# A change to a kernel

A Trainium2 kernel in Tile. Each change is traced through the code before it is run; then its result is given, and at the end why.

## The inputs

From the reference program:

~~~python
D_MODEL = 2048
BATCH = 1
SEQ = 256
DEPTH = 1
D_MIX = D_MODEL
RET_HEADS = 8
RET_DK = 128
RET_DV = 128
RET_QK_WIDTH = RET_HEADS * RET_DK
RET_WIDTH = RET_HEADS * RET_DV
RET_CHUNK = 128
SWA_HEADS = 16
SWA_KV_HEADS = 2
SWA_HEAD_DIM = 64
SWA_WIDTH = SWA_HEADS * SWA_HEAD_DIM
SWA_KV_WIDTH = SWA_KV_HEADS * SWA_HEAD_DIM
WINDOW = 128
MEM_LEN = 256
XA_HEADS = 4
XA_HEAD_DIM = D_MODEL // XA_HEADS
D_FF = 5632
ROPE_THETA = 10000.0
EPS = 1e-6
IN_SIZES = [RET_QK_WIDTH, RET_QK_WIDTH, RET_WIDTH, RET_WIDTH, SWA_WIDTH, SWA_KV_WIDTH, SWA_KV_WIDTH]
IN_COLS = sum(IN_SIZES)
IN_SPLITS = [int(v) for v in np.cumsum(IN_SIZES)[:-1]]
kernel_name = "hymba_retention_swa_macaron_block"
_drawn_inputs = setup_inputs
def setup_inputs(seed: int = 0) -> dict:
    key = jax.random.key(seed)
    ks = jax.random.split(key, 24)
    f32 = jnp.float32
    L, D = DEPTH, D_MODEL
    def w(k, shape, fan_in):
        return jax.random.normal(k, shape, f32) * (fan_in ** -0.5)
    def gain(k, shape):
        return 1.0 + 0.02 * jax.random.normal(k, shape, f32)
    return {
        "x": jax.random.normal(ks[0], (BATCH, SEQ, D), f32),
        "mem": jax.random.normal(ks[1], (BATCH, MEM_LEN, D), f32),
        "ffn1_norm": gain(ks[2], (L, D)),
        "ffn1_w_gate": w(ks[3], (L, D, D_FF), D),
        "ffn1_w_up": w(ks[4], (L, D, D_FF), D),
        "ffn1_w_down": w(ks[5], (L, D_FF, D), D_FF),
        "mix_norm": gain(ks[6], (L, D)),
        "w_in": w(ks[7], (L, D, IN_COLS), D),
        "ret_gn_gain": gain(ks[8], (L, RET_WIDTH)),
        "swa_sinks": 0.5 * jax.random.normal(ks[9], (L, SWA_HEADS), f32),
        "w_out": w(ks[10], (L, D_MIX, D), D_MIX),
        "xa_norm": gain(ks[11], (L, D)),
        "mem_norm": gain(ks[12], (L, D)),
        "xa_wq": w(ks[13], (L, D, D), D),
        "xa_wkv": w(ks[14], (L, D, 2 * D), D),
        "xa_wo": w(ks[15], (L, D, D), D),
        "ffn2_norm": gain(ks[16], (L, D)),
        "ffn2_w_gate": w(ks[17], (L, D, D_FF), D),
        "ffn2_w_up": w(ks[18], (L, D, D_FF), D),
        "ffn2_w_down": w(ks[19], (L, D_FF, D), D_FF),
        "final_norm": gain(ks[20], (D,)),
    }
def setup_inputs(seed=0):
    import zlib
    import numpy as np
    out = dict(_drawn_inputs(seed))
    spreads = {}
    factors = {'ffn1_norm': 5.414,
     'mix_norm': 3.41,
     'ret_gn_gain': 7.801,
     'swa_sinks': 62.656,
     'xa_norm': 8.0,
     'mem_norm': 8.0,
     'ffn2_norm': 7.964,
     'final_norm': 8.242}
    for name, (base, spread) in spreads.items():
        noise = np.random.default_rng([zlib.crc32(name.encode()), seed]).standard_normal(out[name].shape)
        drawn = base * np.exp(spread * noise) if base else spread * noise
        out[name] = __import__('jax').numpy.asarray(drawn.astype(out[name].dtype))
    for name, factor in factors.items():
        out[name] = (out[name] * factor).astype(out[name].dtype)
    return out
~~~

## The kernel

This version passes the check below.

~~~python
import math
from contextlib import ExitStack
import numpy as np
import concourse.bass as bass
import concourse.tile as tile
from concourse import mybir
from concourse.masks import make_identity
from concourse._compat import with_exitstack
F32 = mybir.dt.float32
F32R = mybir.dt.float32r
AF = mybir.ActivationFunctionType
ALU = mybir.AluOpType
AX = mybir.AxisListType
P = 128
S = 256
D = 2048
DFF = 5632
KD = D // P
RH = 8
SH = 16
EPS = 1e-6
NEG = -3.0e38
C_COSR, C_SINR, C_COSS, C_SINS, C_MASK, C_END = 0, 256, 512, 640, 768, 1024
G_FFN1, G_MIX, G_XA, G_MEM, G_FFN2, G_GN = 0, 16, 32, 48, 64, 80
LOOKAHEAD = 3
TAIL = 4
WARM = 12
FIRST = 8
SWA_EVERY = 5
@with_exitstack
def decoder_block(ctx: ExitStack, tc: tile.TileContext, a: dict, out: bass.AP):
    nc = tc.nc
    const = ctx.enter_context(tc.tile_pool(name="const", bufs=1))
    wpool = ctx.enter_context(tc.tile_pool(name="wpool", bufs=4))
    work = ctx.enter_context(tc.tile_pool(name="work", bufs=1))
    small = ctx.enter_context(tc.tile_pool(name="small", bufs=8))
    ps_acc = ctx.enter_context(tc.tile_pool(name="ps_acc", bufs=2, space=bass.MemoryType.PSUM))
    ps_tmp = ctx.enter_context(tc.tile_pool(name="ps_tmp", bufs=4, space=bass.MemoryType.PSUM))
    uid = [0]
    def nm(s):
        uid[0] += 1
        return f"{s}_{uid[0]}"
    def blk(dt=F32R):
        return work.tile([P, 4, 2, S], dt, tag="blk", name=nm("blk"), bufs=13)
    def t2k(dt=F32):
        return work.tile([P, 512], dt, tag="t2k", name=nm("t2k"), bufs=10)
    def tmp_ps(dt=F32):
        return ps_tmp.tile([P, 512], dt, tag="tmp", name=nm("tmp"))
    def sm(n, tag="sm"):
        return small.tile([P, n], F32, tag=tag, name=nm(tag))
    def copy(dst, src, **kw):
        return nc.scalar.activation(dst, src, AF.Copy, **kw)
    def halves(hi, lo, src):
        copy(hi, src)
        nc.vector.tensor_tensor(lo, src, hi, ALU.subtract)
    hT = [const.tile([P, 4, S], F32, tag=f"h{b}", name=f"h{b}") for b in range(4)]
    gains = const.tile([P, 88], F32, tag="gains", name="gains")
    ident = const.tile([P, P], F32, tag="ident", name="ident")
    identr = const.tile([P, P], F32R, tag="identr", name="identr")
    ctab = const.tile([P, C_END], F32, tag="ctab", name="ctab")
    sinks = const.tile([P, SH], F32, tag="sinks", name="sinks")
    mhalf = const.tile([P, 4], F32, tag="mhalf", name="mhalf")
    nc.scalar.dma_start(gains, a["gains"])
    make_identity(nc, ident)
    nc.vector.memset(mhalf, -0.5)
    nc.vector.tensor_copy(identr, ident)
    ones = const.tile([P, P], F32, tag="ones", name="ones")
    nc.vector.memset(ones, 1.0)
    warm = tmp_ps()
    for _ in range(WARM):
        nc.tensor.matmul(warm[:, :P], ident, ident, start=True, stop=True)
    st = {}
    units = []
    tasks = []
    clock = [0]
    def later(delay, fn):
        tasks.append((clock[0] + delay, len(tasks), fn))
    def when(ready, delay, fn):
        def attempt():
            if ready():
                fn()
            else:
                later(1, attempt)
        later(delay, attempt)
    def run_due():
        while True:
            due = [x for x in tasks if x[0] <= clock[0]]
            if not due:
                return
            x = min(due, key=lambda x: (x[0], x[1]))
            tasks.remove(x)
            x[2]()
    def run_until(ready):
        while not ready():
            x = min(tasks, key=lambda x: (x[0], x[1]))
            tasks.remove(x)
            x[2]()
    class Unit:
        def __init__(self, w, index, n, lhs, done, blocks, turned=False, per_half=False):
            self.w, self.n, self.lhs, self.done = w[index], n, lhs, done
            self.blocks, self.turned, self.per_half = list(blocks), turned, per_half
            units.append(self)
        def steps(self):
            per = 1024 // self.n
            out = [
                (self, b, range(i * per, (i + 1) * per), b * (4 // per) + i)
                for b in self.blocks
                for i in range(4 // per)
            ]
            return [x + (i == 0, i == len(out) - 1) for i, x in enumerate(out)]
    def load(w, piece, count):
        wf = wpool.tile([P, 2, 1024], F32, tag="wf", name=nm("wf"), bufs=3)
        nc.sync.dma_start(wf[:, :count, :], w[piece : piece + count].rearrange("c p n -> p c n"))
        return [wf[:, i, :] for i in range(count)]
    def split(wf, n, parts):
        wh, wl = (wpool.tile([P, 1024], F32R, tag=x, name=nm(x)) for x in ("wh", "wl"))
        for i in range(parts):
            cs = slice(i * 1024 // parts, (i + 1) * 1024 // parts)
            halves(wh[:, cs], wl[:, cs], wf[:, cs])
        return [x.rearrange("p (k n) -> p k n", n=n) for x in (wh, wl)]
    def pin():
        prev = {}
        for ins in nc.cur_bb.bb.instructions:
            if ins.engine in prev:
                tc.add_manual_dep(
                    ins, prev[ins.engine].name,
                    mybir.DependencyInfo(mybir.DependencyClass.NoSync, mybir.DependencyReason.DATA),
                    reason="program order",
                )
            prev[ins.engine] = ins
    def run_stream():
        steps = [x for u in units for x in u.steps()]
        steps[:FIRST] = [x for y in zip(steps[: FIRST // 2], steps[FIRST // 2 : FIRST]) for x in y]
        loaded = []
        for i in range(0, FIRST, 2):
            wf = wpool.tile([P, 2, 1024], F32, tag="wf", name=nm("wf"), bufs=3)
            cuts = (0, 512, 1024) if i == 0 else (0, 1024)
            for lo, hi in zip(cuts, cuts[1:]):
                load_x(i // 2, lo // S, hi // S)
                nc.sync.dma_start(wf[:, 0, lo:hi], steps[i][0].w[steps[i][3], :, lo:hi])
            nc.sync.dma_start(wf[:, 1, :], steps[i + 1][0].w[steps[i + 1][3]])
            loaded.extend(wf[:, j, :] for j in range(2))
        ready = {}
        nxt = [0]
        def prepare(upto):
            while nxt[0] < min(upto, len(steps)):
                at = nxt[0]
                if at == len(loaded):
                    u, piece = steps[at][0], steps[at][3]
                    two = at + 1 < len(steps) and steps[at + 1][0] is u and steps[at + 1][3] == piece + 1
                    loaded.extend(load(u.w, piece, 1 + two))
                ready[at] = split(loaded[at], steps[at][0].n, 2 if at == 0 else 1)
                nxt[0] += 1
        def by_tokens(u, acc, x, wh, wl, ks, t, first, last):
            ts = slice(t * P, (t + 1) * P)
            o = acc[:, t, : u.n]
            for i, k in enumerate(ks):
                three(
                    o, x[:, k, 0, ts], x[:, k, 1, ts], wh[:, i, :], wl[:, i, :],
                    first and i == 0, last and i == len(ks) - 1,
                )
        wide_first = [True]
        def by_weights(acc, x, wh, wl, first, last):
            wide = first or (wide_first[0] and not last)
            wide_first[0] = not wide
            def main_pass(closing):
                for k in range(4):
                    for f in range(2):
                        nc.tensor.matmul(
                            acc[:, f, :], wh[:, k, f * P : (f + 1) * P], x[:, k, :, :],
                            start=first and k == 0, stop=closing and k == 3,
                        )
            def low_pass():
                for k in range(4):
                    for f in range(2):
                        nc.tensor.matmul(
                            acc[:, f, :S], wl[:, k, f * P : (f + 1) * P], x[:, k, 0, :], start=False, stop=False
                        )
            if wide:
                main_pass(False)
                low_pass()
            else:
                low_pass()
                main_pass(last)
        held = []
        for at, (u, b, ks, _, first, last) in enumerate(steps):
            if at < FIRST:
                prepare(at + 1)
                run_due()
                prepare(at + 2)
            else:
                run_due()
                if at == FIRST:
                    pin()
                prepare(at + 1 + LOOKAHEAD)
            run_until(lambda: b in u.lhs)
            x = u.lhs[b]
            if first:
                u.acc = [ps_acc.tile([P, 2, 512], F32, tag="acc", name=nm("acc"))] * 2
                if u.per_half:
                    u.acc[1] = ps_acc.tile([P, 2, 512], F32, tag="acc", name=nm("acc"))
            wh, wl = ready.pop(at)
            if u.turned:
                by_weights(u.acc[0], x, wh, wl, first, last)
            else:
                for t in range(2):
                    y = (u, u.acc[t], x, wh, wl, ks, t, first, last)
                    if u.per_half and t == 1 and at >= len(steps) - TAIL:
                        held.append(y)
                    else:
                        by_tokens(*y)
            clock[0] += 1
            if last:
                if u.per_half:
                    u.done(u.acc[0], 0)
                    for y in held:
                        by_tokens(*y)
                    u.done(u.acc[1], 1)
                else:
                    u.done(u.acc[0])
        run_until(lambda: not tasks)
    def turn(src):
        tp = [tmp_ps() for _ in range(2)]
        for kk in range(4):
            for t in range(2):
                nc.tensor.transpose(
                    tp[kk // 2][:, (kk % 2) * S + t * P : (kk % 2) * S + (t + 1) * P], src(t, kk), ident
                )
        return tp
    def split_turned(tp, gcol):
        x = blk()
        for b in range(2):
            v = tp[b].rearrange("p (k s) -> p k s", k=2)
            if gcol is None:
                ks = slice(2 * b, 2 * b + 2)
                halves(x[:, ks, 0, :], x[:, ks, 1, :], v)
            else:
                gained(x[:, 2 * b : 2 * b + 2], v, gcol + 2 * b)
        return x
    def gained(x, v, gcol):
        for k in range(v.shape[1]):
            g = gains[:, gcol + k : gcol + k + 1]
            copy(x[:, k, 0, :], v[:, k, :], scale=g)
            nc.vector.scalar_tensor_tensor(x[:, k, 1, :], v[:, k, :], g, x[:, k, 0, :], ALU.mult, ALU.subtract)
    class Norm:
        def __init__(self, gcol, name):
            self.gcol = gcol
            self.blocks = {}
            self.rs = const.tile([P, 2], F32, tag=name, name=name)
            self.sums = self.rows = None
            self.left = 4
        def block(self, b, src):
            x = blk()
            k = 0
            for v in src:
                gained(x[:, k : k + v.shape[1]], v, self.gcol + 4 * b + k)
                k += v.shape[1]
            self.blocks[b] = x
        def stat(self, src):
            for v in src:
                for k in range(0, v.shape[1], 2):
                    y = t2k()
                    nc.scalar.activation(y.rearrange("p (k s) -> p k s", k=2), v[:, k : k + 2, :], AF.Square)
                    if self.sums is None:
                        self.sums = y
                    else:
                        nc.vector.tensor_tensor(self.sums, self.sums, y, ALU.add)
            self.left -= 1
            if self.left == 0:
                later(3, self.finish)
        def finish(self):
            tp = tmp_ps()
            for t in range(2):
                for i in range(2):
                    at = i * S + t * P
                    nc.tensor.matmul(
                        tp[:, t : t + 1], self.sums[:, at : at + P], ones[:, :1], start=i == 0, stop=i == 1
                    )
            ms = sm(2, "ms")
            nc.vector.tensor_scalar(ms, tp[:, :2], 1.0 / D, EPS, ALU.mult, ALU.add)
            nc.gpsimd.tensor_tensor(self.rs, ms, mhalf[:, :2], ALU.pow)
            later(3, self.spread)
        def spread(self):
            tp = tmp_ps()
            for t in range(2):
                rep = t2k()[:, :P]
                nc.vector.tensor_scalar(rep, ones, self.rs[:, t : t + 1], None, ALU.mult)
                nc.tensor.transpose(tp[:, t * P : (t + 1) * P], rep, ident)
            self.rows = work.tile([P, S], F32, tag="rows", name=nm("rows"), bufs=2)
            copy(self.rows, tp[:, :S])
        def scale(self, t):
            return self.rs[:, t : t + 1]
        def scale_turned(self, x):
            run_until(lambda: self.rows is not None)
            r = self.rows.rearrange("p (o s) -> p o s", o=1).broadcast_to([P, 2, S])
            nc.vector.tensor_tensor(x, x, r, ALU.mult)
    def total(acc):
        x = t2k().rearrange("p (f s) -> p f s", f=2)
        copy(x, acc[:, :, S:])
        nc.vector.tensor_tensor(x, acc[:, :, :S], x, ALU.add)
        return x
    def three(o, ah, al, bh, bl, start, stop):
        nc.tensor.matmul(o, ah, bh, start=start, stop=False)
        nc.tensor.matmul(o, ah, bl, start=False, stop=False)
        nc.tensor.matmul(o, al, bh, start=False, stop=stop)
    def add_to_h(j, acc, factor):
        v = hT[j // 2][:, 2 * (j % 2) : 2 * (j % 2) + 2, :]
        x = t2k().rearrange("p (f s) -> p f s", f=2)
        copy(x, acc[:, :, S:], scale=factor)
        nc.vector.tensor_tensor(v, v, x, ALU.add)
        nc.vector.scalar_tensor_tensor(v, acc[:, :, :S], factor, v, ALU.mult, ALU.add)
    def to_h(w, lhs, factor, blocks, norm=None, then=None):
        def done(acc, j):
            add_to_h(j, acc, factor)
            if norm is not None and j % 2 == 1:
                norm.block(j // 2, [hT[j // 2]])
                norm.stat([hT[j // 2]])
            if then is not None:
                then(j)
        for j in range(8):
            Unit(w, j, 256, lhs, lambda acc, j=j: done(acc, j), blocks, turned=True)
    def ffn(norm, w_gate, w_up, down):
        gated = {}
        made = {}
        acts = {}
        def gate_done(b, f):
            def done(acc):
                s = total(acc)
                def finish():
                    norm.scale_turned(s)
                    nc.scalar.activation(s, s, AF.Silu)
                    gated[b, f] = s
                when(lambda: norm.rows is not None, 1, finish)
            return done
        def up_done(b, f):
            def done(acc):
                s = total(acc)
                def finish():
                    norm.scale_turned(s)
                    nc.vector.tensor_tensor(s, s, gated.pop((b, f)), ALU.mult)
                    if f == 0:
                        made[b] = blk()
                    fs = slice(2 * f, 2 * f + 2)
                    halves(made[b][:, fs, 0, :], made[b][:, fs, 1, :], s)
                    if f == 1:
                        acts[b] = made[b]
                when(lambda: (b, f) in gated, 1, finish)
            return done
        for g, fbs in enumerate((range(0, 6), range(6, 11))):
            for b in fbs:
                for f in range(2):
                    Unit(w_gate, 2 * b + f, 256, norm.blocks, gate_done(b, f), range(4), turned=True)
                    Unit(w_up, 2 * b + f, 256, norm.blocks, up_done(b, f), range(4), turned=True)
            down(g, acts, fbs)
    n1 = Norm(G_FFN1, "n1")
    for b in range(4):
        later(2 * b, lambda b=b: n1.block(b, [hT[b]]))
        later(FIRST + b, lambda b=b: n1.stat([hT[b]]))
    def load_x(b, lo, hi):
        nc.sync.dma_start(hT[b][:, lo:hi, :], a["x"][b * P : (b + 1) * P, lo:hi, :])
    def load_tables():
        nc.sync.dma_start(ctab, a["ctab"])
        nc.sync.dma_start(sinks, a["sinks"])
    later(24, load_tables)
    nmix = Norm(G_MIX, "nmix")
    def near_mix(j):
        if j == 2:
            st["dmat"] = blk(F32).rearrange("p k c s -> p (k c) s")
            nc.sync.dma_start(st["dmat"], a["dmat"].rearrange("p (n s) -> p n s", n=RH))
    def ffn1_down(g, acts, fbs):
        if g == 0:
            to_h(a["ffn1_w_down"], acts, 0.5, fbs)
        else:
            to_h(a["ffn1_w_down"], acts, 0.5, fbs, nmix, near_mix)
    ffn(n1, a["ffn1_w_gate"], a["ffn1_w_up"], ffn1_down)
    mixT = {}
    def rope(x, t, nh, dst):
        c, s1, s2 = (
            ctab[:, at + t * 64 : at + t * 64 + w].rearrange("p (o d) -> p o d", o=1).broadcast_to([P, nh, w])
            for at, w in ((C_COSS, 64), (C_SINS, 32), (C_SINS + 32, 32))
        )
        r = t2k()[:, : nh * 64].rearrange("p (n d) -> p n d", n=nh)
        nc.vector.tensor_tensor(r[:, :, :32], x[:, :, 32:], s1, ALU.mult)
        nc.vector.tensor_tensor(r[:, :, 32:], x[:, :, :32], s2, ALU.mult)
        nc.vector.tensor_tensor(x, x, c, ALU.mult)
        nc.vector.tensor_tensor(dst, x, r, ALU.add)
    def scaled(acc, t, n, norm):
        x = t2k()
        copy(x[:, :n], acc[:, t, :n], scale=norm.scale(t))
        return x
    def skv_done(acc):
        box = blk().rearrange("p k c s -> p (k c s)")
        st["k"] = box[:, :1024].rearrange("p (g c s) -> p g c s", g=2, c=2)
        st["v"] = box[:, 1024:1536].rearrange("p (t c d) -> p t c d", t=2, c=2)
        kd = []
        for t in range(2):
            x = scaled(acc, t, 256, nmix)
            halves(st["v"][:, t, 0, :], st["v"][:, t, 1, :], x[:, P:S])
            r = t2k()[:, :S].rearrange("p (g c d) -> p g c d", g=2, c=2)
            rope(x[:, :P].rearrange("p (g d) -> p g d", g=2), t, 2, r[:, :, 0, :])
            nc.vector.tensor_copy(r[:, :, 1, :], r[:, :, 0, :])
            kd.append(r)
        def turned():
            tp = tmp_ps()
            for g in range(2):
                for t in range(2):
                    nc.tensor.transpose(
                        tp[:, g * S + t * P : g * S + (t + 1) * P], kd[t][:, g, :, :].rearrange("p c d -> p (c d)"),
                        ident,
                    )
            halves(st["k"][:, :, 0, :], st["k"][:, :, 1, :], tp.rearrange("p (g s) -> p g s", g=2))
        later(4, turned)
    def swa_group(g, t, heads, q, probs):
        nh = len(heads)
        nkey = (t + 1) * P
        per = S // nkey
        s = t2k()
        sv3 = s.rearrange("p (n k) -> p n k", n=nh)
        mask = ctab[:, C_MASK + S - nkey : C_MASK + S].rearrange("p (o k) -> p o k", o=1).broadcast_to([P, per, nkey])
        for b in range(2):
            ps = tmp_ps().rearrange("p (n c k) -> p n c k", n=per, c=2)
            for n in range(per):
                nc.tensor.matmul(
                    ps[:, n, :, :], q[:, heads[b * per + n], t * P : (t + 1) * P], st["k"][:, g, :, :nkey],
                    start=True, stop=True,
                )
            sb = sv3[:, b * per : (b + 1) * per, :]
            nc.vector.scalar_tensor_tensor(sb, ps[:, :, 0, :], 64 ** -0.5, mask, ALU.mult, ALU.add)
            nc.vector.scalar_tensor_tensor(sb, ps[:, :, 1, :], 64 ** -0.5, sb, ALU.mult, ALU.add)
        h0 = g * 8 + heads[0]
        sk = sinks[:, h0 : h0 + nh]
        m, nmx, den, es = (sm(4, x)[:, :nh] for x in ("m", "nmx", "den", "es"))
        nc.vector.tensor_reduce(m, sv3, AX.X, ALU.max)
        nc.vector.tensor_tensor(m, m, sk, ALU.max)
        nc.vector.tensor_scalar(nmx, m, -1.0, None, ALU.mult)
        nc.vector.tensor_tensor(es, sk, m, ALU.subtract)
        for n in range(nh):
            nc.scalar.activation(sv3[:, n, :], sv3[:, n, :], AF.Exp, bias=nmx[:, n : n + 1], accum_out=den[:, n : n + 1])
        nc.scalar.activation(es, es, AF.Exp)
        nc.vector.tensor_tensor(den, den, es, ALU.add)
        nc.vector.reciprocal(den, den)
        nc.vector.tensor_tensor(
            sv3, sv3, den.rearrange("p (n o) -> p n o", o=1).broadcast_to([P, nh, nkey]), ALU.mult
        )
        def second():
            tp = tmp_ps()
            for n in range(4):
                nc.tensor.transpose(tp[:, n * P : (n + 1) * P], s[:, n * P : (n + 1) * P], ident)
            tv = tp.rearrange("p (n b s) -> p n b s", n=nh, b=t + 1)
            if not probs:
                if t == 0:
                    probs.append([t2k(F32R).rearrange("p (n s) -> p n s", n=4) for _ in range(2)])
                else:
                    x = blk().rearrange("p k c s -> p k (c s)").rearrange("p k (n s) -> p k n s", n=4)
                    probs.extend([x[:, 2 * kb, :, :], x[:, 2 * kb + 1, :, :]] for kb in range(2))
            ns = slice(heads[0] % 4, heads[0] % 4 + nh)
            for kb in range(t + 1):
                hi, lo = probs[kb]
                halves(hi[:, ns, :], lo[:, ns, :], tv[:, :, kb, :])
            if ns.stop == 4:
                later(3, lambda: swa_values(g, t, heads[-1] // 4, probs))
        later(5, second)
    def swa_values(g, t, u, probs):
        o = tmp_ps()
        for odd in range(2):
            od = o[:64, odd * S : (odd + 1) * S]
            for kb in range(t + 1):
                ph, pl = (x[:, odd::2, :] for x in probs[kb])
                vh, vl = (st["v"][:, kb, c, g * 64 : (g + 1) * 64] for c in range(2))
                three(od, vh, vl, ph, pl, kb == 0, kb == t)
        x = st["swa"][g][:, 2 * u : 2 * u + 2, :, t * P : (t + 1) * P]
        for odd in range(2):
            rows = slice(odd * 64, odd * 64 + 64)
            halves(x[rows, :, 0, :], x[rows, :, 1, :], o[:64, odd * S : (odd + 1) * S].rearrange("p (k s) -> p k s", k=2))
        st["swa_left"] -= 1
        if st["swa_left"] == 0:
            mixT[2], mixT[3] = st["swa"]
    def sq_done(g):
        def done(acc):
            if g == 0:
                st["swa"] = [blk() for _ in range(2)]
                st["swa_left"] = 8
            z = blk().rearrange("p k c s -> p (k c s)").rearrange("p (t n c d) -> p t n c d", t=2, n=8, c=2)
            q = blk().rearrange("p k c s -> p (k c) s")
            for t in range(2):
                x = scaled(acc, t, 512, nmix)
                r = t2k().rearrange("p (n d) -> p n d", n=8)
                rope(x.rearrange("p (n d) -> p n d", n=8), t, 8, r)
                halves(z[:, t, :, 0, :], z[:, t, :, 1, :], r)
            def turned(b):
                for n in (4 * b, 4 * b + 2):
                    tp = tmp_ps(F32R)
                    for i in range(2):
                        for t in range(2):
                            nc.tensor.transpose(
                                tp[:, i * S + t * P : i * S + (t + 1) * P],
                                z[:, t, n + i, :, :].rearrange("p c d -> p (c d)"), identr,
                            )
                    copy(q[:, n : n + 2, :], tp.rearrange("p (n s) -> p n s", n=2))
                probs = []
                for t, heads, p in (
                    (0, range(4 * b, 4 * b + 4), []),
                    (1, range(4 * b, 4 * b + 2), probs),
                    (1, range(4 * b + 2, 4 * b + 4), probs),
                ):
                    st["swa_at"] = max(st.get("swa_at", 0) + SWA_EVERY, clock[0] + 1)
                    later(st["swa_at"] - clock[0], lambda t=t, heads=tuple(heads), p=p: swa_group(g, t, heads, q, p))
            later(5, lambda: turned(0))
            later(6, lambda: turned(1))
        return done
    def rqk_done(g, which, f):
        def done(acc):
            x = total(acc)
            def finish():
                if "rot" not in st:
                    st["rot"] = ctab[:, C_COSR : C_COSR + 512].rearrange("p (c s) -> p c s", c=2)
                    nmix.scale_turned(st["rot"])
                if which == 0 and f == 0:
                    st["qk"] = blk(F32)
                qk = st["qk"]
                cos, sin = (
                    st["rot"][:, c, :].rearrange("p (o s) -> p o s", o=1).broadcast_to([P, 2, S]) for c in range(2)
                )
                r = t2k().rearrange("p (f s) -> p f s", f=2)
                nc.vector.tensor_tensor(r[:64], x[64:], sin[64:], ALU.mult)
                nc.vector.tensor_tensor(r[64:], x[:64], sin[:64], ALU.mult)
                nc.vector.tensor_tensor(x, x, cos, ALU.mult)
                nc.vector.tensor_tensor(qk[:, 2 * f : 2 * f + 2, which, :], x, r, ALU.add)
                if which == 1:
                    for i in (2 * f, 2 * f + 1):
                        later(2 + i % 2, lambda i=i: ret_scores(g, i, qk))
            later(1, finish)
        return done
    def ret_scores(g, i, qk):
        ps = tmp_ps()
        nc.tensor.matmul(ps[:, :S], qk[:, i, 1, :P], qk[:, i, 0, :], start=True, stop=True)
        nc.tensor.matmul(ps[:, S : S + P], qk[:, i, 1, P:], qk[:, i, 0, P:], start=True, stop=True)
        sT = t2k()
        dm = st["dmat"][:, g * 4 + i, :]
        nc.vector.tensor_tensor(sT[:, :S], ps[:, :S], dm, ALU.mult)
        nc.vector.tensor_tensor(sT[:, S : S + P], ps[:, S : S + P], dm[:, :P], ALU.mult)
        st["sT", g, i] = sT
    def rv_done(g):
        def done(acc):
            v = [scaled(acc, t, 512, nmix) for t in range(2)]
            st["ret"] = v
            def half(t):
                o = tmp_ps()
                for i in range(4):
                    sT = st["sT", g, i]
                    cols = slice(i * P, (i + 1) * P)
                    if t == 0:
                        nc.tensor.matmul(o[:, cols], sT[:, :P], v[0][:, cols], start=True, stop=True)
                    else:
                        nc.tensor.matmul(o[:, cols], sT[:, P:S], v[0][:, cols], start=True, stop=False)
                        nc.tensor.matmul(o[:, cols], sT[:, S : S + P], v[1][:, cols], start=False, stop=True)
                mv = sm(8, "mv")
                rs = sm(4, "gnr")
                ve = sm(4, "gnv")
                for i in range(4):
                    bs = sm(6, "bs")
                    nc.vector.bn_stats(bs, o[:, i * P : (i + 1) * P])
                    nc.vector.bn_aggr(mv[:, 2 * i : 2 * i + 2], bs)
                mv3 = mv.rearrange("p (n c) -> p n c", c=2)
                nc.vector.tensor_scalar(ve, mv3[:, :, 1], EPS, None, ALU.add)
                nc.gpsimd.tensor_tensor(rs, ve, mhalf, ALU.pow)
                for i in range(4):
                    cols = slice(i * P, (i + 1) * P)
                    nc.vector.tensor_scalar(
                        v[t][:, cols], o[:, cols], mv[:, 2 * i : 2 * i + 1], rs[:, i : i + 1],
                        ALU.subtract, ALU.mult,
                    )
            later(2, lambda: half(1))
            later(3, lambda: half(0))
        return done
    def rg_done(g):
        def done(acc):
            ret = st["ret"]
            for t in range(2):
                sg = t2k()
                nc.scalar.activation(sg, acc[:, t, :], AF.Silu, scale=nmix.scale(t))
                nc.vector.tensor_tensor(ret[t], ret[t], sg, ALU.mult)
            def turned():
                tp = turn(lambda t, kk: ret[t][:, kk * P : (kk + 1) * P])
                mixT[g] = split_turned(tp, G_GN + 4 * g)
            later(3, turned)
        return done
    Unit(a["w_in_skv"], 0, 256, nmix.blocks, skv_done, range(4))
    for g in range(2):
        Unit(a["w_in_sq"], g, 512, nmix.blocks, sq_done(g), range(4))
    for g in range(2):
        for which in range(2):
            for f in range(2):
                Unit(
                    a["w_in_rqk"], which * 4 + g * 2 + f, 256, nmix.blocks, rqk_done(g, which, f), range(4), turned=True
                )
        Unit(a["w_in_rvg"], g, 512, nmix.blocks, rv_done(g), range(4))
        Unit(a["w_in_rvg"], 2 + g, 512, nmix.blocks, rg_done(g), range(4))
    nxa = Norm(G_XA, "nxa")
    nmem = Norm(G_MEM, "nmem")
    keys, vals, xo = {}, {}, {}
    def mem_block(b):
        m = [t2k().rearrange("p (k s) -> p k s", k=2) for _ in range(2)]
        for i in range(2):
            nc.sync.dma_start(m[i], a["mem"][b * P : (b + 1) * P, 2 * i : 2 * i + 2, :])
        def made():
            nmem.block(b, m)
            nmem.stat(m)
        later(3, made)
    def out_done(j):
        if j % 2 == 1:
            nxa.stat([hT[j // 2]])
        if j == 1:
            for b in range(4):
                later(1 + 4 * b, lambda b=b: mem_block(b))
    to_h(a["w_out"], mixT, 1.0, (2, 3, 0, 1), None, out_done)
    def put_done(norm, dst, i, f, then=None):
        def done(acc):
            s = total(acc)
            def finish():
                norm.scale_turned(s)
                if f == 0:
                    dst[i] = blk()
                fs = slice(2 * f, 2 * f + 2)
                halves(dst[i][:, fs, 0, :], dst[i][:, fs, 1, :], s)
                if f == 1 and then is not None:
                    later(1, then)
            later(1, finish)
        return done
    def v_done(i):
        def done(acc):
            v = blk().rearrange("p k c s -> p (k c s)").rearrange("p (c t n) -> p c t n", c=2, t=2)
            for t in range(2):
                copy(v[:, 0, t, :], acc[:, t, :], scale=nmem.scale(t))
                nc.vector.scalar_tensor_tensor(
                    v[:, 1, t, :], acc[:, t, :], nmem.scale(t), v[:, 0, t, :], ALU.mult, ALU.subtract
                )
            vals[i] = v
            if i == 2:
                for b in range(4):
                    later(2 + 2 * b, lambda b=b: nxa.block(b, [hT[b]]))
        return done
    for i in range(4):
        for f in range(2):
            Unit(a["xa_wk"], 2 * i + f, 256, nmem.blocks, put_done(nmem, keys, i, f), range(4), turned=True)
    for i in range(4):
        Unit(a["xa_wv"], i, 512, nmem.blocks, v_done(i), range(4))
    xscale = 512 ** -0.5
    queries = {}
    def attend(i):
        q, k, v = queries[i], keys[i], vals[i]
        ps = tmp_ps()
        for t in range(2):
            ts = slice(t * P, (t + 1) * P)
            for d in range(4):
                three(
                    ps[:, t * S : (t + 1) * S], q[:, d, 0, ts], q[:, d, 1, ts], k[:, d, 0, :], k[:, d, 1, :],
                    d == 0, d == 3,
                )
        m, den = sm(2, "xm"), sm(2, "xden")
        p = t2k()
        nc.vector.tensor_reduce(m, ps.rearrange("p (t k) -> p t k", t=2), AX.X, ALU.max)
        nc.vector.tensor_scalar(m, m, -xscale, None, ALU.mult)
        for t in range(2):
            nc.scalar.activation(
                p[:, t * S : (t + 1) * S], ps[:, t * S : (t + 1) * S], AF.Exp,
                bias=m[:, t : t + 1], scale=xscale, accum_out=den[:, t : t + 1],
            )
        nc.vector.reciprocal(den, den)
        for t in range(2):
            ts = slice(t * S, (t + 1) * S)
            nc.vector.tensor_scalar(p[:, ts], p[:, ts], den[:, t : t + 1], None, ALU.mult)
        def probs():
            tq = tmp_ps()
            for mt in range(2):
                for t in range(2):
                    nc.tensor.transpose(
                        tq[:, mt * S + t * P : mt * S + (t + 1) * P], p[:, t * S + mt * P : t * S + (mt + 1) * P], ident
                    )
            ph, pl = (t2k(F32R) for _ in range(2))
            halves(ph, pl, tq)
            def values():
                o = [tmp_ps() for _ in range(2)]
                for d in range(4):
                    ds = slice(d * P, (d + 1) * P)
                    for mt in range(2):
                        ms = slice(mt * S, (mt + 1) * S)
                        three(
                            o[d // 2][:, (d % 2) * S : (d % 2) * S + S], v[:, 0, mt, ds], v[:, 1, mt, ds],
                            ph[:, ms], pl[:, ms], mt == 0, mt == 1,
                        )
                xo[i] = split_turned(o, None)
            later(1, values)
        later(2, probs)
    for i in range(4):
        for f in range(2):
            Unit(
                a["xa_wq"], 2 * i + f, 256, nxa.blocks,
                put_done(nxa, queries, i, f, lambda i=i: attend(i)), range(4), turned=True,
            )
    n2 = Norm(G_FFN2, "n2")
    to_h(a["xa_wo"], xo, 1.0, range(4), n2, lambda j: begin_ffn2(j))
    h = []
    parts = const.tile([P, 2, 5], F32, tag="parts", name="parts")
    frs = const.tile([P, 2], F32, tag="frs", name="frs")
    fgain = {}
    def turn_h(b):
        if b == 0:
            h.extend(blk(F32).rearrange("p k c s -> p (k c s)") for _ in range(2))
        tp = [tmp_ps() for _ in range(2)]
        for t in range(2):
            for k in range(4):
                nc.tensor.transpose(tp[t][:, k * P : (k + 1) * P], hT[b][:, k, t * P : (t + 1) * P], ident)
            copy(h[t][:, b * 512 : (b + 1) * 512], tp[t])
    def squares(part, src):
        junk = t2k()
        nc.scalar.activation(junk[:, : src.shape[-1]], src, AF.Square, accum_out=part)
    def ffn2_down(g, acts, fbs):
        for nb in range(4):
            if g == 0:
                Unit(a["ffn2_w_down"], nb, 512, acts, lambda acc, nb=nb: first_down(nb, acc), fbs)
            elif nb < 3:
                Unit(a["ffn2_w_down"], nb, 512, acts, lambda acc, nb=nb: last_down(nb, acc), fbs)
            else:
                Unit(a["ffn2_w_down"], nb, 512, acts, very_last, fbs, per_half=True)
    def add_down(acc, t, at, width, a0=0):
        hs = h[t][:, at : at + width]
        nc.vector.scalar_tensor_tensor(hs, acc[:, t, a0 : a0 + width], 0.5, hs, ALU.mult, ALU.add)
        return hs
    def first_down(nb, acc):
        for t in range(2):
            add_down(acc, t, nb * 512, 512)
    def last_down(nb, acc):
        for b in (2, 3) if nb == 2 else (nb,):
            fgain[b] = t2k()
            nc.sync.dma_start(fgain[b], a["final_norm"][:, b * 512 : (b + 1) * 512].broadcast_to([P, 512]))
        for t in range(2):
            hs = add_down(acc, t, nb * 512, 512)
            squares(parts[:, t, nb : nb + 1], hs)
            nc.vector.tensor_tensor(hs, hs, fgain[nb], ALU.mult)
    def very_last(acc, t):
        for c in range(2):
            hs = add_down(acc, t, 1536 + c * S, S, c * S)
            squares(parts[:, t, 3 + c : 4 + c], hs)
        rs = frs[:, t : t + 1]
        ms = sm(1, "ms")
        nc.vector.tensor_reduce(ms, parts[:, t, :], AX.X, ALU.add)
        nc.vector.tensor_scalar(ms, ms, 1.0 / D, EPS, ALU.mult, ALU.add)
        nc.gpsimd.tensor_tensor(rs, ms, mhalf[:, :1], ALU.pow)
        for b in (1, 0, 3, 2):
            o = t2k()
            hs = h[t][:, b * 512 : (b + 1) * 512]
            if b == 3:
                nc.vector.scalar_tensor_tensor(o, hs, rs, fgain[3], ALU.mult, ALU.mult)
            elif b == 1:
                nc.vector.tensor_scalar(o, hs, rs, None, ALU.mult)
            else:
                copy(o, hs, scale=rs)
            nc.sync.dma_start(out[t * P : (t + 1) * P, b * 512 : (b + 1) * 512], o)
    def begin_ffn2(j):
        if j == 7:
            for b in range(4):
                later(6 + 4 * b, lambda b=b: turn_h(b))
    ffn(n2, a["ffn2_w_gate"], a["ffn2_w_up"], ffn2_down)
    run_stream()
def _tables():
    f = np.float32
    pos = np.arange(S, dtype=f)
    cols = np.zeros((P, C_END), f)
    for d, cc, cs in ((128, C_COSR, C_SINR), (64, C_COSS, C_SINS)):
        inv = f(10000.0) ** (-np.arange(0, d, 2, dtype=f) / f(d))
        ang = pos[:, None] * inv[None, :]
        cos, sin = np.cos(ang), np.sin(ang)
        cos = np.concatenate([cos, cos], axis=1)
        if d == 128:
            cols[:, cc : cc + S] = cos.T
            cols[:, cs : cs + S] = np.concatenate([sin, -sin], axis=1).T
        else:
            sin = np.concatenate([-sin, sin], axis=1)
            cols[:, cc : cc + P] = np.concatenate([cos[:P], cos[P:]], axis=1)
            cols[:, cs : cs + P] = np.concatenate([sin[:P], sin[P:]], axis=1)
    q = np.arange(P)[:, None]
    k = np.arange(P)[None, :]
    cols[:, C_MASK : C_MASK + P] = np.where(k > q, 0.0, NEG)
    cols[:, C_MASK + P : C_MASK + S] = np.where(k <= q, 0.0, NEG)
    j = np.arange(P)[:, None].astype(np.float64)
    c = np.arange(S)[None, :].astype(np.float64)
    dmat = np.zeros((P, RH * S), f)
    for n in range(RH):
        lg = np.log1p(-np.exp2(-5.0 - n))
        dmat[:, n * S : (n + 1) * S] = np.where(c >= j, np.exp(np.maximum(c - j, 0.0) * lg), 0.0) * 128.0 ** -0.5
    return cols, dmat
def _pieces(w, n):
    k = 1024 // n
    return w.reshape(w.shape[0] // (k * P), k, P, w.shape[1] // n, n).transpose(3, 0, 2, 1, 4).reshape(
        w.shape[1] // n, -1, P, 1024
    )
def _turned(x):
    return x.T.reshape(4, 4, P, S).transpose(0, 2, 1, 3).reshape(4 * P, 4, S)
def kernel(**inputs):
    import concourse.bacc as _bacc
    from concourse.bass_utils import run_bass_kernel_spmd as _run
    x = {k: np.asarray(v) for k, v in inputs.items()}
    arrays = {
        "x": _turned(x["x"][0]),
        "mem": _turned(x["mem"][0]),
        "gains": np.concatenate(
            [x[n].reshape(-1, P) for n in ("ffn1_norm", "mix_norm", "xa_norm", "mem_norm", "ffn2_norm", "ret_gn_gain")]
        ).T,
        "sinks": np.broadcast_to(x["swa_sinks"].reshape(1, SH), (P, SH)),
        "final_norm": x["final_norm"].reshape(1, D),
    }
    arrays["ctab"], arrays["dmat"] = _tables()
    w = {n: x[n][0] for n in x if x[n].ndim == 3}
    for n in ("ffn1_w_gate", "ffn1_w_up", "ffn1_w_down", "w_out", "xa_wq", "xa_wo", "ffn2_w_gate", "ffn2_w_up"):
        arrays[n] = _pieces(w[n], 256)
    arrays["ffn2_w_down"] = _pieces(w["ffn2_w_down"], 512)
    arrays["w_in_rqk"] = _pieces(w["w_in"][:, :2048], 256)
    arrays["w_in_rvg"] = _pieces(w["w_in"][:, 2048:4096], 512)
    arrays["w_in_sq"] = _pieces(w["w_in"][:, 4096:5120], 512)
    arrays["w_in_skv"] = _pieces(w["w_in"][:, 5120:], 256)
    arrays["xa_wk"] = _pieces(w["xa_wkv"][:, :D], 256)
    arrays["xa_wv"] = _pieces(w["xa_wkv"][:, D:], 512)
    arrays = {f"in_{k}": np.ascontiguousarray(v) for k, v in arrays.items()}
    nc = _bacc.Bacc("TRN2", target_bir_lowering=False, num_devices=1)
    aps = {
        k[3:]: nc.dram_tensor(k, v.shape, mybir.dt.from_np(v.dtype), kind="ExternalInput").ap()
        for k, v in arrays.items()
    }
    out = nc.dram_tensor("out", (S, D), F32, kind="ExternalOutput").ap()
    with tile.TileContext(nc) as tc:
        decoder_block(tc, aps, out)
    r = _run(nc, [arrays], core_ids=[0])
    return r.results[0]["out"].reshape(1, S, D)
~~~

## The check

Each version is built for the chip and then run in the instruction-level simulator with its race detector on. The run must end, and the outputs must be finite and agree with the reference within bounds. A version can fail by a data race, a semaphore race, a deadlock, NaN or inf, wrong values, a read of memory that it has not written, or a refusal by the build. The simulator fills memory that was never written with NaN and refuses most reads of bytes that still belong to an earlier tile. Tile gives a tile its slot at its first write; tiles of one tag take their slots in the order in which the code first writes them, while other ready work may be reordered; a deadlock over slots is found when the kernel is built.

## Change 1, to the kernel above

~~~diff
--- before.py
+++ after.py
@@ -25,7 +25,7 @@
 LOOKAHEAD = 3
 TAIL = 4
 WARM = 12
-FIRST = 8
+FIRST = 16
 SWA_EVERY = 5
 @with_exitstack
 def decoder_block(ctx: ExitStack, tc: tile.TileContext, a: dict, out: bass.AP):
@@ -96,14 +96,14 @@
             tasks.remove(x)
             x[2]()
     class Unit:
-        def __init__(self, w, index, n, lhs, done, blocks, turned=False, per_half=False):
-            self.w, self.n, self.lhs, self.done = w[index], n, lhs, done
-            self.blocks, self.turned, self.per_half = list(blocks), turned, per_half
+        def __init__(self, w, index, n, lhs, done, blocks, turned=False, per_half=False, pair=False):
+            self.w, self.n, self.lhs, self.done = w[2 * index : 2 * index + 2] if pair else w[index], n, lhs, done
+            self.blocks, self.turned, self.per_half, self.pair = list(blocks), turned, per_half, pair
             units.append(self)
         def steps(self):
             per = 1024 // self.n
             out = [
-                (self, b, range(i * per, (i + 1) * per), b * (4 // per) + i)
+                (self, b, range(i * per, (i + 1) * per), b if self.pair else b * (4 // per) + i)
                 for b in self.blocks
                 for i in range(4 // per)
             ]
@@ -112,11 +112,24 @@
         wf = wpool.tile([P, 2, 1024], F32, tag="wf", name=nm("wf"), bufs=3)
         nc.sync.dma_start(wf[:, :count, :], w[piece : piece + count].rearrange("c p n -> p c n"))
         return [wf[:, i, :] for i in range(count)]
+    def load_pair(w, piece, cuts=(0, 1024)):
+        wf = wpool.tile([P, 2, 1024], F32, tag="wf", name=nm("wf"), bufs=3)
+        src = w[:, piece].rearrange("f p n -> p f n")
+        for lo, hi in zip(cuts, cuts[1:]):
+            nc.sync.dma_start(wf[:, :, lo:hi], src[:, :, lo:hi])
+        v = wf.rearrange("p f (k n) -> p k f n", n=S)
+        return [v[:, 2 * i : 2 * i + 2] for i in range(2)]
     def split(wf, n, parts):
         wh, wl = (wpool.tile([P, 1024], F32R, tag=x, name=nm(x)) for x in ("wh", "wl"))
-        for i in range(parts):
-            cs = slice(i * 1024 // parts, (i + 1) * 1024 // parts)
-            halves(wh[:, cs], wl[:, cs], wf[:, cs])
+        if len(wf.shape) == 4:
+            dst = [x.rearrange("p (k f n) -> p k f n", k=2, f=2) for x in (wh, wl)]
+            for i in range(parts):
+                ks = slice(i * 2 // parts, (i + 1) * 2 // parts)
+                halves(dst[0][:, ks], dst[1][:, ks], wf[:, ks])
+        else:
+            for i in range(parts):
+                cs = slice(i * 1024 // parts, (i + 1) * 1024 // parts)
+                halves(wh[:, cs], wl[:, cs], wf[:, cs])
         return [x.rearrange("p (k n) -> p k n", n=n) for x in (wh, wl)]
     def pin():
         prev = {}
@@ -132,14 +145,22 @@
         steps = [x for u in units for x in u.steps()]
         steps[:FIRST] = [x for y in zip(steps[: FIRST // 2], steps[FIRST // 2 : FIRST]) for x in y]
         loaded = []
-        for i in range(0, FIRST, 2):
-            wf = wpool.tile([P, 2, 1024], F32, tag="wf", name=nm("wf"), bufs=3)
+        for i in range(0, FIRST, 4):
             cuts = (0, 512, 1024) if i == 0 else (0, 1024)
             for lo, hi in zip(cuts, cuts[1:]):
-                load_x(i // 2, lo // S, hi // S)
-                nc.sync.dma_start(wf[:, 0, lo:hi], steps[i][0].w[steps[i][3], :, lo:hi])
-            nc.sync.dma_start(wf[:, 1, :], steps[i + 1][0].w[steps[i + 1][3]])
-            loaded.extend(wf[:, j, :] for j in range(2))
+                load_x(i // 4, lo // S, hi // S)
+                if i == 0:
+                    if lo == 0:
+                        wf = wpool.tile([P, 2, 1024], F32, tag="wf", name=nm("wf"), bufs=3)
+                        src = steps[0][0].w[:, steps[0][3]].rearrange("f p n -> p f n")
+                    nc.sync.dma_start(wf[:, :, lo:hi], src[:, :, lo:hi])
+            if i == 0:
+                v = wf.rearrange("p f (k n) -> p k f n", n=S)
+                both = [[v[:, 2 * j : 2 * j + 2] for j in range(2)]]
+            else:
+                both = [load_pair(steps[i][0].w, steps[i][3])]
+            both.append(load_pair(steps[i + 1][0].w, steps[i + 1][3]))
+            loaded.extend(both[j][h] for h in range(2) for j in range(2))
         ready = {}
         nxt = [0]
         def prepare(upto):
@@ -147,6 +168,9 @@
                 at = nxt[0]
                 if at == len(loaded):
                     u, piece = steps[at][0], steps[at][3]
+                    if u.pair:
+                        loaded.extend(load_pair(u.w, piece))
+                        continue
                     two = at + 1 < len(steps) and steps[at + 1][0] is u and steps[at + 1][3] == piece + 1
                     loaded.extend(load(u.w, piece, 1 + two))
                 ready[at] = split(loaded[at], steps[at][0].n, 2 if at == 0 else 1)
@@ -249,6 +273,7 @@
             self.rs = const.tile([P, 2], F32, tag=name, name=name)
             self.sums = self.rows = None
             self.left = 4
+            self.ready = False
         def block(self, b, src):
             x = blk()
             k = 0
@@ -267,7 +292,7 @@
                         nc.vector.tensor_tensor(self.sums, self.sums, y, ALU.add)
             self.left -= 1
             if self.left == 0:
-                later(3, self.finish)
+                later(2, self.finish)
         def finish(self):
             tp = tmp_ps()
             for t in range(2):
@@ -279,6 +304,7 @@
             ms = sm(2, "ms")
             nc.vector.tensor_scalar(ms, tp[:, :2], 1.0 / D, EPS, ALU.mult, ALU.add)
             nc.gpsimd.tensor_tensor(self.rs, ms, mhalf[:, :2], ALU.pow)
+            self.ready = True
             later(3, self.spread)
         def spread(self):
             tp = tmp_ps()
@@ -323,39 +349,46 @@
         gated = {}
         made = {}
         acts = {}
-        def gate_done(b, f):
+        def gate_done(b):
             def done(acc):
-                s = total(acc)
-                def finish():
-                    norm.scale_turned(s)
-                    nc.scalar.activation(s, s, AF.Silu)
-                    gated[b, f] = s
-                when(lambda: norm.rows is not None, 1, finish)
+                assert norm.ready
+                gated[b] = [t2k() for _ in range(2)]
+                for t in range(2):
+                    nc.scalar.activation(gated[b][t], acc[:, t, :], AF.Silu, scale=norm.scale(t))
             return done
-        def up_done(b, f):
+        def up_done(b):
             def done(acc):
-                s = total(acc)
-                def finish():
-                    norm.scale_turned(s)
-                    nc.vector.tensor_tensor(s, s, gated.pop((b, f)), ALU.mult)
-                    if f == 0:
-                        made[b] = blk()
-                    fs = slice(2 * f, 2 * f + 2)
-                    halves(made[b][:, fs, 0, :], made[b][:, fs, 1, :], s)
-                    if f == 1:
-                        acts[b] = made[b]
-                when(lambda: (b, f) in gated, 1, finish)
+                s = gated.pop(b)
+                box = blk(F32).rearrange("p k c s -> p (k c s)").rearrange("p (w b n) -> p w b n", w=2, b=4)
+                squares = box[:, 0].rearrange("p b (q t j) -> p q b t j", q=4, t=2)
+                for t in range(2):
+                    nc.vector.scalar_tensor_tensor(s[t], acc[:, t, :], norm.scale(t), s[t], ALU.mult, ALU.mult)
+                    nc.vector.transpose(squares[:, :, :, t, :], s[t].rearrange("p (q b j) -> p q b j", q=4, b=4))
+                later(1, lambda: move(b, box))
             return done
+        def move(b, box):
+            for i in range(4):
+                for j in range(4):
+                    nc.scalar.dma_start(box[32 * j : 32 * j + 32, 1, i, :], box[32 * i : 32 * i + 32, 0, j, :])
+            later(2, lambda: made(b, box))
+        def made(b, box):
+            x = blk()
+            for t in range(2):
+                src = box[:, 1].rearrange("p a (q t j) -> p q t a j", q=4, t=2)[:, :, t]
+                hi, lo = (
+                    x[:, :, c, t * P : (t + 1) * P].rearrange("p q (a j) -> p q a j", a=4) for c in range(2)
+                )
+                halves(hi, lo, src)
+            acts[b] = x
         for g, fbs in enumerate((range(0, 6), range(6, 11))):
             for b in fbs:
-                for f in range(2):
-                    Unit(w_gate, 2 * b + f, 256, norm.blocks, gate_done(b, f), range(4), turned=True)
-                    Unit(w_up, 2 * b + f, 256, norm.blocks, up_done(b, f), range(4), turned=True)
+                Unit(w_gate, b, 512, norm.blocks, gate_done(b), range(4), pair=True)
+                Unit(w_up, b, 512, norm.blocks, up_done(b), range(4), pair=True)
             down(g, acts, fbs)
     n1 = Norm(G_FFN1, "n1")
     for b in range(4):
-        later(2 * b, lambda b=b: n1.block(b, [hT[b]]))
-        later(FIRST + b, lambda b=b: n1.stat([hT[b]]))
+        later(max(4 * b - 1, 0), lambda b=b: n1.block(b, [hT[b]]))
+        later(4 * b + (b < 3), lambda b=b: n1.stat([hT[b]]))
     def load_x(b, lo, hi):
         nc.sync.dma_start(hT[b][:, lo:hi, :], a["x"][b * P : (b + 1) * P, lo:hi, :])
     def load_tables():
~~~

### Trace

1. Hunks in order.
- `FIRST` goes 8 to 16: the interleaved and pinned prefix of steps.
- `Unit` gains `pair`: `w` becomes a two-index slice and the piece number becomes `b`.
- `load_pair` is new: tag `wf`, [P,2,1024], returning two [P,2,2,256] views.
- `split` gains a 4-D branch writing `wh`/`wl`.
- The `run_stream` prologue makes eight `wf` tiles instead of four; `prepare` gains a pair branch.
- `Norm` gains `ready`; `finish` runs after 2 ticks, not 3.
- `ffn` uses token-major accumulators, Silu with a per-partition scale, a VectorE transpose into a `blk` box, 16 SBUF-to-SBUF DMAs on the scalar queue, then `halves` into a `blk`.
- The `n1` block and stat times change.

2. Weight indexing. `_pieces(w, 256)` of the [2048, 5632] gate gives [22, 4, 128, 1024]. `w[2*index : 2*index+2]` with index 0..10 ends at 20:22, in range. `w[:, piece]` has shape [2,128,1024], and piece b holds rows 512b..512b+511 as (k 4, n 256). The view "p f (k n) -> p k f n" cut at `2*i : 2*i+2` gives k = 2i, 2i+1, each with f = 0, 1. The destination "(k f n)" lays the two 256-wide column groups side by side, so the final n=512 view is [P,2,512]. `steps` yields `range(0,2)` and `range(2,4)` for each b, matching the halves. For at = 0, parts = 2 gives ks 0:1 and 1:2, and the load cuts at 512 bring k 0,1 for both f first. The bytes are covered.

3. Does `loaded` match the interleaved order? The first 16 steps are gate(b0,i0), up(b0,i0), gate(b0,i1), up(b0,i1), and so on. The loop takes i = 0, 4, 8, 12, loading steps[i] (gate b) and steps[i+1] (up b), and extends with h outside, j inside: gate h0, up h0, gate h1, up h1. At nxt = 16, `len(loaded)` is 16, so `load_pair` adds two and `continue` returns to split entry 16; 18 repeats this. Odd entries find their half present. The order agrees.

4. Can eight `wf` tiles on three slots jam under `pin()`? The SP order is x0 and tile 1 in halves, tile 2, x1, tile 3, tile 4, x2, tile 5, tile 6, x3, tile 7, tile 8. Tile 4 waits for the readers of tile 1, splits 0 and 2. These precede `block(1)` (tick 3) on ScalarE and VectorE and need x0, tiles 1 and 2 and free `wh` slots. Tile 5 waits for splits 1 and 3. Tile 6 waits for 4 and 6, which need tile 3 and matmuls on blocks 0 and 1; x1 is already ahead. `block(2)` is at tick 7, after split 7; x2 precedes tile 5. x3 sits behind tile 6, and `block(3)` at tick 11 follows split 11 (tile 6). Tile 7 waits for 5 and 7, tile 8 for 8 and 10. Each `wh` slot (4) waits for matmuls four steps back. Every wait points backward, so no cycle forms.

5. Does `assert norm.ready` hold? Stats run at ticks 1, 5, 9, 12; the last schedules `finish` at 14. Gate 0's last step is at = 14, where `run_due` executes `finish` before the matmuls and `done`. It holds exactly. For n2, the j = 7 completion schedules `finish` two ticks on and gate 0 needs eight steps. For nmix, `skv_done` comes after four steps. The sums read by `finish` were written at tick 12, before it on VectorE, so pinned order has no backward edge.

6. PSUM. `ps_acc` is 2 tiles of 2 banks and `ps_tmp` is 4 banks: 8. `by_tokens` writes `acc[:, t, :512]`, one full bank per t, with start only on the first step's first k. Gate 0 and up 0 interleave in separate tiles, so no start bit clears another group's bits. All of acc is written before it is read.

7. Activation path. Silu reads acc with `scale=norm.scale(t)`, a [P,1] pointer, as `rg_done` does. `scalar_tensor_tensor` has one PSUM tensor input and one from SBUF, which is legal. Product: silu(gate·r)·(up·r), correct.

8. The transpose. The box has 2048 floats, w=2, b=4, so n=256 = q4·t2·j32. Input feature is q·128 + b·32 + r, token t·128 + 32i + c. VectorE transposes 32×32 blocks, so partition 32i+r, slot b, (q,t,c) holds that value. Both operands have shape [P,4,4,32] with unit innermost runs of 32, three free dims at most. Whether the builder accepts a multi-dimensional transpose operand is not printed; the Trainium skill's Vector engine page gives only the 32×32 block behaviour, and the streamed order here agrees with it.

9. The moves. `box[32j.., 1, i, :] <- box[32i.., 0, j, :]` places partition 32j+r, slot i. `made` reads "(q t j) -> p q t a j" at t, giving feature q·128+32j+r and token t·128+32a+c; x's target is `t*P` + 32a + c. This is the layout `w_down` expects (512b + 128k + p). The 16 DMAs cover all of w=1, and two transposes cover all of w=0. Partitions move through dim 0 only, as the DMA page of the Trainium skill requires. Source and destination regions are disjoint, and Tile orders transpose, DMA and copy by tile access.

10. Name clash: `made = {}` is rebound by `def made(b, box)` before any closure runs; nothing indexes the dict. The local `squares` shadows the later function only inside `up_done`.

11. `blk` slots, 13. ffn1: 4 norm blocks + 6 acts + 1 box = 11. ffn2: 4 + 2 for `h` + 6 + 1 = 13 when x5 is made beside its box. It fits exactly. Could box 6 arrive before the acts free? Its write follows the whole group 0 down in code, whose matmuls need no new `blk` beyond that of x5. Boxes free after their `halves`, and the next box comes 16 steps later. At the end of ffn1: 5 acts, 4 nmix, 1 dmat, plus at most the last box, 11.

12. `t2k`, 10 slots: two per gate, consumed in place; stat holds one sum. ffn2's `fgain` tiles come after the last gate pair. `n1.rows` and `n2.rows` are still written though unread, which harms nothing. Down step 4 or 5 needs the last act, made 3 ticks after up; `run_until` covers any shortfall.

13. Split operands: `wf[:, ks]` has free dims k, f, n, three, and the destination is contiguous. The `made` source has q, a, j, also three. Both inputs of each subtract start at partition 0.

14. Weighing. No slot, order or value fault was found. The riskiest access is the cross-partition box move and its re-read, closed by `box[32 * j : 32 * j + 32, 1, i, :]` agreeing with the "p q t a j" view. The tightest resource is `blk` at 13 of 13. The residual doubt is the builder's treatment of the 4-D transpose. The forecast is that the version passes.

Verdict before the run: it passes the check (chance of passing: 80 in 100).

### Result

The version passed the check.

## Why change 1 passed

A near version read memory that it had not written, or went out of bounds:

~~~text
RuntimeError: Attempt to read data for sbuf tensor n1_105 (id: 17) accessed memory that's uninitialized
~~~

From that version to this one:

~~~diff
--- before.py
+++ after.py
@@ -274,4 +274,5 @@
             self.sums = self.rows = None
             self.left = 4
+            self.ready = False
         def block(self, b, src):
             x = blk()
@@ -292,5 +293,5 @@
             self.left -= 1
             if self.left == 0:
-                later(3, self.finish)
+                later(2, self.finish)
         def finish(self):
             tp = tmp_ps()
@@ -304,4 +305,5 @@
             nc.vector.tensor_scalar(ms, tp[:, :2], 1.0 / D, EPS, ALU.mult, ALU.add)
             nc.gpsimd.tensor_tensor(self.rs, ms, mhalf[:, :2], ALU.pow)
+            self.ready = True
             later(3, self.spread)
         def spread(self):
@@ -350,4 +352,5 @@
         def gate_done(b):
             def done(acc):
+                assert norm.ready
                 gated[b] = [t2k() for _ in range(2)]
                 for t in range(2):
@@ -385,6 +388,6 @@
     n1 = Norm(G_FFN1, "n1")
     for b in range(4):
-        later(2 * b, lambda b=b: n1.block(b, [hT[b]]))
-        later(FIRST + b, lambda b=b: n1.stat([hT[b]]))
+        later(max(4 * b - 1, 0), lambda b=b: n1.block(b, [hT[b]]))
+        later(4 * b + (b < 3), lambda b=b: n1.stat([hT[b]]))
     def load_x(b, lo, hi):
         nc.sync.dma_start(hT[b][:, lo:hi, :], a["x"][b * P : (b + 1) * P, lo:hi, :])
~~~

The likeliest break is the removed wait. The kernel before the change deferred the gate with `when(lambda: norm.rows is not None, 1, finish)`; now `gate_done` reads `norm.scale(t)`, a slice of `rs`, as soon as the unit ends. With 16 interleaved steps, gate 0 closes in step 14.

The stats run at ticks 1, 5, 9 and 12. `later(2, self.finish)` puts `finish` at tick 14, where `run_due` traces it before step 14's matmuls and `done`. The `nc.gpsimd.tensor_tensor(self.rs, ...)` write thus precedes the Silu in program order, and Tile can order the pair. `assert norm.ready` checks this at build time.

The near version kept `later(FIRST + b, ...)` with `FIRST = 16`: stats at 16 to 19, `finish` at 22. Gate 0's Silu and up 0's multiply were traced before any write of `n1.rs`. Its message names sbuf tensor `n1_105`, evidently that [P, 2] tile; the reader is likely the first Silu, since the message names no instruction.

The new stat times with `later(3, ...)` would give tick 15, one too late, and the assert would stop the build (not run). The rule comes from the code and the message: a dependency follows traced order, so a read traced before its write is not held back for it.

The trace in hindsight. Step 5 decided it: ticks 1, 5, 9, 12, then `finish` at 14, ahead of `done`; the recount agrees. Step 12 is false for ffn2: "Down step 4 or 5 needs the last act". That holds for ffn1, with one step per block; in ffn2 n = 512 gives two steps per block, so the last act is first read at unit step 10 or 8, counted from 0. The slack is larger, so nothing changes. Step 4 overstates one wait: splits 4 and 6 reuse the slots of splits 0 and 2, whose matmuls are both on block 0, so no matmul on block 1 is needed; the wait still points backward. Step 8 left the builder's acceptance of the multi-dimensional `nc.vector.transpose` operands open; the build and simulator accepted them, and the values agreed. The pass says nothing further about the chip.

To carry over. When a change replaces a deferred, readiness-guarded read with an immediate one, count the tick at which the producer is traced against the tick of the first reader, including any constant such as `FIRST` that shifts either.
